# A change to a kernel

A Trainium2 kernel in raw Bass. Each change is traced through the code before it is run; then its result is given, and at the end why.

## The inputs

From the reference program:

~~~python
D_MODEL = 1024
BATCH = 1
SEQ = 256
DEPTH = 2
DEC_BATCH = 8
DEC_SEQ = 4
PAST_LEN = 2048
PAGE_SIZE = 128
MIX = D_MODEL
HEAD_DIM = 64
A_W = MIX // 4
B_W = (3 * MIX) // 8
C_W = MIX - A_W - B_W
A_DK = HEAD_DIM
A_DV = HEAD_DIM
A_HEADS = A_W // A_DV
B_BD = HEAD_DIM
B_BLOCKS = B_W // B_BD
C_DK = HEAD_DIM
C_DV = HEAD_DIM
C_HEADS = C_W // C_DV
LRU_C = 8.0
CONV_W = 4
CHUNK = 64
DN_CONV_CH = 2 * C_HEADS * C_DK + C_W
IN_SPLITS = (A_HEADS * A_DK, A_HEADS * A_DK, A_W, A_W, B_W, B_W,
             C_HEADS * C_DK, C_HEADS * C_DK, C_W, C_W, C_HEADS, C_HEADS)
N_IN = sum(IN_SPLITS)
PEER_HEADS = 8
PEER_DQ = 128
PEER_NKEYS = 128
PEER_TOPK = 16
PEER_N = PEER_NKEYS * PEER_NKEYS
PEER_BLOCK = 256
EPS = 1e-6
kernel_name = 'hymba_hgrn2_rglru_gdn_peer_step'
~~~

The reference program's inputs, by name, type and shape:

~~~text
x_prompt: float32 [1, 256, 1024]
x_sample: float32 [8, 4, 1024]
state_hgrn: float32 [2, 8, 4, 64, 64]
state_lru_h: float32 [2, 8, 384]
state_lru_conv: float32 [2, 8, 3, 384]
state_dn: float32 [2, 8, 6, 64, 64]
state_dn_conv: float32 [2, 8, 3, 1152]
c_prompt: float32 [1, 1024]
c_sample: float32 [8, 1024]
w_ada: float32 [2, 1024, 6144]
b_ada: float32 [2, 6144]
norm1_g: float32 [2, 1024]
norm2_g: float32 [2, 1024]
w_in: float32 [2, 1024, 3340]
lb_param: float32 [2, 256]
a_norm_g: float32 [2, 64]
lru_conv_w: float32 [2, 4, 384]
lru_conv_b: float32 [2, 384]
lru_wa: float32 [2, 6, 64, 64]
lru_ba: float32 [2, 384]
lru_wx: float32 [2, 6, 64, 64]
lru_bx: float32 [2, 384]
lru_L: float32 [2, 384]
dn_conv_w: float32 [2, 4, 1152]
dn_A_log: float32 [2, 6]
dn_dt_bias: float32 [2, 6]
dn_norm_g: float32 [2, 64]
w_out: float32 [2, 1024, 1024]
peer_wq: float32 [2, 1024, 1024]
peer_k1: float32 [2, 128, 64]
peer_k2: float32 [2, 128, 64]
peer_u: float32 [2, 16384, 1024]
peer_v: float32 [2, 16384, 1024]
final_norm_g: float32 [1024]
~~~

## The kernel

This version passes the check below. Parts that the changes do not touch are left out, as marked.

~~~python
from contextlib import ExitStack, contextmanager
import concourse.bass as bass
from concourse import mybir
F32 = mybir.dt.float32
BF16 = mybir.dt.bfloat16
F32R = mybir.dt.float32r
U32 = mybir.dt.uint32
ALU = mybir.AluOpType
ACT = mybir.ActivationFunctionType
AX = mybir.AxisListType.X
ds = bass.ds
P = 128
D = 1024
KD = D // P
# ... lines 15 to 17 left out
NP = 256
NB, NS = 8, 4
NT = NP + NB * NS
# ... lines 21 to 26 left out
RING = 3
PARTS = 3
# ... lines 29 to 36 left out
XRING = 4
HC = 8
COND = 32
T_BETA = 0
# ... lines 41 to 67 left out
SW = NP + NB * SS
# ... lines 69 to 104 left out
class Chain:
    def __init__(self, eng, sem, base=0):
        self.eng, self.sem, self.base, self.n = eng, sem, base, 0
    def __call__(self, ins):
        self.n += 1
        ins.then_inc(self.sem, 1)
        self.eng.wait_ge(self.sem, self.base + self.n)
class Steps:
    def __init__(self, eng, sem):
        self.eng, self.sem, self.n = eng, sem, 0
    def __call__(self, ins):
        self.n += 1
        ins.then_inc(self.sem, 1)
        return self.n
    def wait(self, n):
        self.eng.wait_ge(self.sem, n)
# ... lines 121 to 139 left out
def spread(ap, axis, n):
    ap = ap.unsqueeze(axis)
    shape = list(ap.shape)
    shape[axis] = n
    return ap.broadcast_to(shape)
def batched(ap):
    return ap.rearrange("p k (b s) -> p k b s", b=NB)
def clear(nc, sems):
    numbers = sorted(s.num for s in sems)
    first = 0
    for n in range(1, len(numbers) + 1):
        if n == len(numbers) or numbers[n] != numbers[n - 1] + 1:
            nc.sync.sem_clear(range(numbers[first], numbers[n - 1] + 1))
            first = n
@contextmanager
def signals(nc, m, names):
    ctx = ExitStack()
    m.stage += 1
    sems = {n: ctx.enter_context(nc.semaphore(f"{n}_of_{m.stage}")) for n in names.split()}
    clear_retired(nc, m)
    yield sems
    m.retired.append((ctx, sems))
def clear_retired(nc, m):
    for ctx, sems in m.retired:
        clear(nc, sems.values())
        ctx.close()
    m.retired.clear()
class Memory:
    def __init__(self, nc, ctx):
        self.retired, self.stage = [], 0
        def sb(name, shape, dtype=F32):
            return ctx.enter_context(nc.sbuf_tensor(name, shape, dtype))
        self.x = sb("x_res", [P, KD, NT])
        self.ring = sb("ring", [P, RING, D])
# ... lines 174 to 179 left out
        self.gain = sb("gain", [P, 2, KD, 1 + NB])
        self.cond = sb("cond", [P, KD, COND])
        self.rms = sb("rms", [P, NT])
# ... lines 183 to 193 left out
        self.loaded = [ctx.enter_context(nc.semaphore(f"tile_loaded{i}")) for i in range(RING)]
        self.fetched = [ctx.enter_context(nc.semaphore(f"row_fetched{i}")) for i in range(ROWS)]
        self.done = [ctx.enter_context(nc.semaphore(f"tile_done{i}")) for i in range(RING)]
        self.xloaded = [ctx.enter_context(nc.semaphore(f"extra_loaded{i}")) for i in range(XRING)]
        self.xdone = [ctx.enter_context(nc.semaphore(f"extra_done{i}")) for i in range(XRING)]
# ... lines 199 to 272 left out
    def wait_tile(self, eng, n):
        eng.wait_ge(self.loaded[n % RING], 16 * (n // RING + 1))
    def wait_done(self, eng, n):
        eng.wait_ge(self.done[n % RING], n // RING + 1)
def load_tiles(eng, m, stream, l, first, end):
    for n in range(first, end):
        if n >= RING:
            m.wait_done(eng, n - RING)
        eng.dma_start(m.ring[:, n % RING, :], stream[l, n, :, :]).then_inc(m.loaded[n % RING], 16)
def load_many(eng, m, stream, l, first, end):
    turns = (end - first) // RING
    with eng.Fori(0, turns) as g:
        for j in range(RING):
            n = first + j
            eng.wait_ge(m.done[n % RING], g + n // RING)
            eng.dma_start(m.ring[:, n % RING, :], stream[l, g * RING + n, :, :]).then_inc(m.loaded[n % RING], 16)
    load_tiles(eng, m, stream, l, first + turns * RING, end)
def scale_shift(steps, m, which, ready):
    v, shift = steps.eng, 3 * which * KD
# ... lines 292 to 294 left out
    for k in range(KD):
        hs = m.h[:, k, NP:NT].rearrange("p (b s) -> p b s", b=NB)
        steps.wait(at)
        gained = steps(v.tensor_tensor(hs, hs, spread(m.gain[:, which, k, 1:], 2, NS), ALU.mult))
# ... lines 299 to 302 left out
        steps.wait(gained)
        v.tensor_tensor(hs, hs, spread(m.mod[:, shift + k, 1:], 2, NS), ALU.add).then_inc(ready, 1)
# ... lines 305 to 308 left out
def residual(steps, m, which, k, psum, tmp, ready):
# ... lines 310 to 314 left out
    steps.wait(gated)
# ... lines 316 to 326 left out
def split_high(eng, m, s, first, g, j, half):
    t, q = first + j, 2 * j + half
    if half == 0:
        eng.wait_ge(m.loaded[t % RING], g * 16 + 16 * (t // RING + 1))
    eng.wait_ge(s["parts_used"], g * 2 * RING + (q + 1))
    eng.activation(m.parts[:, q % PARTS, 0, :], half_tile(m, t, half), ACT.Copy).then_inc(s["hi_ready"], 1)
def split_low(eng, m, s, first, g, j, half):
    t, q = first + j, 2 * j + half
    eng.wait_ge(s["hi_ready"], g * 2 * RING + (q + 1))
    eng.tensor_tensor(m.parts[:, q % PARTS, 1, :], half_tile(m, t, half), m.parts[:, q % PARTS, 0, :].bitcast(F32),
                      ALU.subtract).then_inc(m.done[t % RING] if half else s["lo_ready"], 1)
def wait_low(eng, m, s, first, g, j, half):
    t = first + j
    if half:
        eng.wait_ge(m.done[t % RING], g + (t // RING + 1))
    else:
        eng.wait_ge(s["lo_ready"], g * RING + (j + 1))
def each_tile(eng, first, end, body, ring=RING):
# ... lines 345 to 355 left out
def split_product(pe, m, s, first, g, j, hr, out, tokens, columns=None):
    for half in range(2):
        hi, lo = part(m, 2 * j + half, 0), part(m, 2 * j + half, 1)
        pe.wait_ge(s["hi_ready"], g * 2 * RING + (2 * j + half + 1))
# ... lines 360 to 369 left out
        mm.then_inc(s["parts_used"], 1)
# ... lines 371 to 377 left out
def load_extra(eng, m, extra, stream, l, e):
    if e >= XRING:
        eng.wait_ge(m.xdone[e % XRING], e // XRING)
    eng.dma_start(extra[:, e % XRING, :], stream[l, T_X + e, :, :]).then_inc(m.xloaded[e % XRING], 16)
def ada_tile(pe, m, extra, i, ps):
    if i % 2:
        e = i // 2
        pe.wait_ge(m.xloaded[e % XRING], 16 * (e // XRING + 1))
        ada_product(pe, m, i % KD, extra[:, e % XRING, :], ps).then_inc(m.xdone[e % XRING], 1)
    else:
        t = ring_tile(i)
        m.wait_tile(pe, t)
        ada_product(pe, m, i % KD, m.ring[:, t % RING, :], ps).then_inc(m.done[t % RING], 1)
# ... lines 391 to 397 left out
    for half in range(2):
# ... lines 399 to 404 left out
def copy_rows(act, m, s, rows, ps, n):
    e = (KD * n + KD - 1) // 2
    act.wait_ge(m.xdone[e % XRING], e // XRING + 1)
    act.activation(rows, ps[:, 0:2 * P], ACT.Copy).then_inc(s["rows_out"], 1)
def copy_columns(act, m, s, ps, n, done):
    act.wait_ge(s["cols_ready"], done)
# ... lines 411 to 414 left out
def norm_gain(link, m, which, norm=None):
    norm = m.par(("norm1", "norm2")[which]) if norm is None else norm
    scale = m.mod[:, (3 * which + 1) * KD:(3 * which + 2) * KD, :]
    link(link.eng.scalar_tensor_tensor(m.gain[:, which, :, :], scale, 1.0, spread(norm, 2, 1 + NB), ALU.add, ALU.mult))
def setup_block(nc, m, stream, x_in, c_in, keep_in):
    names = ("cond_loaded keep_loaded x_loaded cond_ready step squares_ready sums_ready root_ready rows_ready rows_out "
             "cols_ready cols_out")
    with signals(nc, m, names) as s, signals(nc, m, "ada_loaded0 ada_loaded1 ada_loaded2 ada_loaded3") as loaded, \
            nc.psum_tensor("ps_first", [P, 2, 512], F32) as ps, nc.psum_tensor("ps_sum", [P, 512], F32) as ps_sum, \
# ... lines 424 to 427 left out
        first = KD * SECTIONS.index(0)
        @block.sync
        def _(sp):
            sp.dma_start(m.x[:, :, :], x_in).then_inc(s["x_loaded"], 16)
            sp.dma_start(m.keep[:, :], keep_in).then_inc(s["keep_loaded"], 16)
            sp.dma_start(m.cond[:, :, :], c_in).then_inc(s["cond_loaded"], 16)
            for g in range(4):
                for i in range(share):
# ... lines 436 to 441 stand in the diff
            for k in range(KD):
                square_column(act, m, k, s["squares_ready"])
            act.wait_ge(s["sums_ready"], 1)
            act.wait_ge(s["keep_loaded"], 16)
            root_of_mean(act, m, ps_sum[:, 0:NT]).then_inc(s["root_ready"], 1)
            act.wait_ge(s["cond_loaded"], 16)
            act.activation(m.cond[:, :, :], m.cond[:, :, :], ACT.Silu).then_inc(s["cond_ready"], 1)
# ... lines 449 to 456 left out
        def _(pe):
            pe.wait_ge(s["keep_loaded"], 16)
            for k in range(KD):
                pe.wait_ge(s["squares_ready"], k + 1)
                mm = sum_column(pe, m, k, ps_sum[:, 0:NT])
            mm.then_inc(s["sums_ready"], 1)
            pe.wait_ge(s["cond_ready"], 1)
            for i in range(2):
                for k in range(KD):
                    a = i * KD + k
                    if a % share == 0:
                        pe.wait_ge(loaded[f"ada_loaded{a // share}"], 16 * share)
# ... lines 469 to 473 left out
        @block.vector
        def _(v):
            link = Chain(v, s["step"])
            v.wait_ge(s["root_ready"], 1)
            link(v.reciprocal(m.rms[:, :], m.rms[:, :]))
            v.wait_ge(s["cols_out"], 2)
            add_bias(link, m, 0, 2 * KD, m.first_bias)
# ... lines 481 to 488 stand in the diff
    with signals(nc, m, names) as s, nc.psum_tensor("ps_z", [P, 4, 512], F32) as ps_z, \
# ... lines 490 to 496 stand in the diff
                s["states_loaded"], 16)
            load_many(sp, m, stream, l, RING, T_LOCAL0 + RING)
            sp.wait_ge(s["mixc_loaded"], 16)
            sp.wait_ge(s["states_loaded"], 16)
        @block.scalar
        def _(act):
            act.sem_inc(s["parts_used"], PARTS)
            def high(k):
                act.wait_ge(s["scaled"], k + 1)
                act.activation(hr[:, 0, k, 0:NP], m.h[:, k, 0:NP], ACT.Identity, bias=shift[:, k, 0:1]).then_inc(s["h_hi"], 1)
            high(0)
            high(1)
            act.wait_ge(s["samples_scaled"], 1)
            act.activation(hr[:, 0, :, NP:NT], m.h[:, :, NP:NT], ACT.Copy).then_inc(s["samples_hi"], 1)
# ... lines 511 to 520 stand in the diff
                act.wait_ge(s["tok_turned"], 1)
                act.activation(m.tok[:, 0:2, :], tok_ps[:, 0:4 * C_HEADS].rearrange("p (t c) -> p t c", t=2), ACT.Copy)
                act.wait_ge(s["pads_ready"], 4)
                act.activation(m.tok[0:32, 2, :], tok_ps[0:32, 4 * C_HEADS:6 * C_HEADS], ACT.Copy).then_inc(s["tok_out"], 1)
            def silu(g):
                t = slice(3 * g, 3 * g + 3)
                act.wait_ge(s["conv_done"], g + 2)
                act.activation(m.qkv[:, t, 0:NP], m.yc[:, t, 0:NP], ACT.Silu).then_inc(s["qkv_ready"], 1)
                act.activation(batched(m.qkv[:, t, NP:NT]),
                               m.yc[:, t, XP:XW].rearrange("p k (b s) -> p k b s", b=NB)[:, :, :, 0:NS],
                               ACT.Silu).then_inc(s["qkv_ready"], 1)
            def squares(g):
                act.wait_ge(s["qkv_ready"], 2 * g + 2)
                act.activation(m.sq[:, 3 * g:3 * g + 3, :], m.qkv[:, 3 * g:3 * g + 3, :], ACT.Square)
            for t in range(1 + IN_TILES):
                for q in range(PARTS + 2 * t, min(PARTS + 2 * t + 2, 2 * (1 + IN_TILES))):
                    split_high(act, m, s, T_BETA, 0, q // 2, q % 2)
                if t == 0:
                    act.wait_ge(s["parts_used"], 2 + PARTS)
# ... lines 540 to 542 left out
                if n == SILU_AT:
                    act.wait_ge(s["soft_in"], 1)
                    act.activation(m.sp_w, m.sp_w, ACT.Exp, scale=-1.0)
                    act.activation(m.alog, m.par("a_log"), ACT.Exp).then_inc(s["soft_exp"], 1)
                act.wait_ge(s["parts_used"], 2 * (t + 1) + PARTS)
                src = ps_z[:, t % 4, 0:NT]
                if z in CONV_Z:
                    ext = m.xb[:, z - 8, :] if z < 14 else m.xc[:, z - 14, :]
                    act.activation(ext[:, CONV - 1:XP], src[:, 0:NP], ACT.Copy)
                    act.activation(ext[:, XP:XW].rearrange("p (b s) -> p b s", b=NB)[:, :, CONV - 1:],
                                   src[:, NP:NT].rearrange("p (b s) -> p b s", b=NB), ACT.Copy).then_inc(s["z_out"], 1)
                else:
                    f = ACT.Silu if z in SILU_Z else ACT.Sigmoid if z in SIGM_Z else ACT.Gelu_apprx_tanh if z in GELU_Z else ACT.Copy
                    slot = z if z < 8 else z - 3 if z < 14 else z - 12
                    act.activation(m.zact[:, slot, :], src, f).then_inc(s["z_out"], 1)
                if n == 0:
                    tokens()
                elif Z_ORDER[n] == SIGM_Z[-1]:
                    act.wait_ge(s["tok_out"], 1)
                    act.activation(m.beta[:, :, :], m.tok[:, :, 0:C_HEADS], ACT.Sigmoid)
                elif n in (SILU_AT, SILU_AT + 2, SILU_AT + 4):
                    silu((n - SILU_AT) // 2)
                elif n in (SILU_AT + 1, SILU_AT + 3):
                    squares((n - SILU_AT) // 2)
# ... lines 567 to 572 stand in the diff
                                 m.par(name).rearrange("p (k b s) -> p k b s", k=n, b=NB)).then_inc(s["pads_ready"], 1)
            pool.memset(m.xb[:, :, 0:CONV - 1], 0.0)
            pool.memset(m.xc[:, :, 0:CONV - 1], 0.0).then_inc(s["pads_ready"], 1)
            pool.memset(m.tok[:, 2, :], 0.0).then_inc(s["pads_ready"], 1)
# ... lines 577 to 583 stand in the diff
            def low(k):
# ... lines 585 to 611 stand in the diff
                for t in tiles:
                    src, tap = ext[:, t, k:k + YW], w[:, 4 * t + k:4 * t + k + 1]
                    if k:
                        v.wait_ge(s["conv_step"], count[0] - len(tiles) + 1)
                        i = v.scalar_tensor_tensor(y[:, t, 0:YW], src, tap, y[:, t, 0:YW], ALU.mult, ALU.add)
                    elif bias is None:
                        i = v.tensor_scalar(y[:, t, 0:YW], src, tap, None, ALU.mult)
                    else:
                        i = v.tensor_scalar(y[:, t, 0:YW], src, tap, bias[:, t:t + 1], ALU.mult, ALU.add)
                    count[0] += 1
                    i.then_inc(s["conv_step"], 1)
            nsp = B_TILES
            sp_in, sp_w, sp_s, sp_z, sp_p = m.sp_in, m.sp_w, m.sp_s, m.sp_z, m.sp_p
            def soft_in():
                v.wait_ge(s["tok_out"], 1)
# ... lines 627 to 630 left out
                v.tensor_tensor(sp_w, sp_w, sp_in, ALU.max).then_inc(s["soft_in"], 1)
            def soft_first():
                v.wait_ge(s["soft_exp"], 1)
# ... lines 634 to 649 left out
            for t in range(1, 1 + IN_TILES):
# ... lines 651 to 655 left out
                elif n == CONV_AT:
                    v.wait_ge(s["pads_ready"], 4)
                if 0 <= n - CONV_AT < 4 * CONV:
                    part, k = (n - CONV_AT) // CONV, (n - CONV_AT) % CONV
                    v.wait_ge(s["z_out"], 3 * part + 4)
# ... lines 661 to 664 left out
                    if k == CONV - 1:
                        v.wait_ge(s["conv_step"], count[0])
                        v.sem_inc(s["conv_done"], 1)
                if n == CONV_AT + CONV:
                    v.tensor_copy(m.xcb[:, :, 0:NP], m.yb[:, :, 0:NP])
                    v.tensor_copy(batched(m.xcb[:, :, NP:NT]),
                                  m.yb[:, :, XP:XW].rearrange("p k (b s) -> p k b s", b=NB)[:, :, :, 0:NS])
# ... lines 672 to 677 left out
                elif n == IN_TILES - 2:
                    soft_last()
        @block.tensor
        def _(pe):
            def turn_tokens():
                pe.wait_ge(s["z_out"], 1)
                for t in range(3):
                    n = min(P, NT - t * P)
# ... lines 686 to 692 stand in the diff
                    pe.wait_ge(s["z_out"], t - 3)
                if t == 2:
                    turn_tokens()
                split_product(pe, m, s, T_BETA, 0, t, hr, ps_z[:, t % 4, 0:NT], NT, s["h_lo"] if t == 0 else None)
def keep_busy(pe, m, out, n):
    operand = m.keep[:, 0:2 * P].bitcast(BF16)
    for _ in range(n):
        pe.matmul(out, operand[:, 0:P], operand, start=True, stop=True)
def blocks(x, sample, lo, hi):
    x, c = (x[:, :, NP:NT], NS) if sample else (x[:, :, 0:NP], HC)
    return x.rearrange("p a (n c) -> p a n c", c=c)[:, :, :, lo:hi]
def kinds(d):
    return (False, True) if d < NS else (False,)
def length(sample):
    return NS if sample else HC
# ... lines 708 to 711 left out
def local_block(nc, m, l, extra, stream, ps_mod):
    names = ("lb_ready lb_out f_ready since_ready pool_step kt_ready step gates_out a_ready root_in root_ready "
             "qk_sums qk_root qk_inverse qk_spread resets_ready outs_ready rows_out "
             "cols_ready cols_out")
    with signals(nc, m, names) as s, nc.psum_tensor("ps_q", [P, 7, 512], F32) as ps, nc.Block() as block:
# ... lines 717 to 741 left out
        def _(pe):
# ... lines 743 to 756 left out
            mm.then_inc(m.done[T_GATE % RING], 1)
# ... lines 758 to 769 left out
        def _(act):
# ... lines 771 to 787 left out
            act.activation(th[:, :, :], th[:, :, :], ACT.Sqrt, scale=-1.0).then_inc(s["root_ready"], 1)
# ... lines 789 to 825 left out
        def _(v):
            link = Chain(v, s["step"])
            v.tensor_tensor(lb, m.par("lb")[:, A_PAIRS:2 * A_PAIRS], m.par("lb")[:, 0:A_PAIRS], ALU.subtract).then_inc(
# ... lines 829 to 859 left out
            v.wait_ge(s["root_ready"], 1)
# ... lines 861 to 864 left out
            hs = hext[:, :, NP:SW].rearrange("p k (b s) -> p k b s", b=NB)
# ... lines 866 to 879 left out
def hgrn_block(nc, m, l, extra, stream, ps_mod):
# ... lines 881 to 887 left out
    with signals(nc, m, names) as s, nc.psum_tensor("ps_sums", [P, 3, 512], F32) as ps_sums, \
            nc.psum_tensor("ps_outer", [P, 4, 512], F32) as ps_outer, nc.Block() as block:
# ... lines 890 to 892 left out
        after = [f.take(BLOCKS, HD)]
# ... lines 894 to 959 left out
        def _(pe):
            def distance(d):
# ... lines 962 to 967 left out
                mm.then_inc(s["sums_ready"], 1)
# ... lines 969 to 995 left out
            def products(step):
                pe.wait_ge(s["vm_ready"], step + 1)
                for pair in range(A_PAIRS):
                    if step >= 2:
                        pe.wait_ge(s[f"after{pair}"], HALF * (step - 1))
# ... lines 1001 to 1053 left out
        def _(ve):
            steps = Steps(ve, s["step"])
            summed = {}
# ... lines 1057 to 1061 left out
            def values(d):
                ve.wait_ge(s["sums_ready"], d + 1)
# ... lines 1064 to 1070 left out
                for k in kinds(d):
                    tmp[k] = compact(prod_s if k else prod_p, k, d)
                    steps.wait(summed[k])
                    valued[k] = steps(ve.tensor_tensor(tmp[k], a[k], blocks(v, k, 0, length(k) - d), ALU.mult))
                for k in kinds(d):
                    steps.wait(valued[k])
# ... lines 1077 to 1084 left out
            steps.wait(steps.n)
# ... lines 1086 to 1109 left out
            steps.wait(last)
def flat(ap):
    return ap.rearrange("p a b -> p (a b)")
def delta_block(nc, m, l):
    H, C, G, LEVELS = C_HEADS, HD, 2, 6
# ... lines 1115 to 1120 left out
    with signals(nc, m, names) as s, nc.psum_tensor("ps_delta", [P, 8, 512], F32) as ps, nc.Block() as block:
# ... lines 1122 to 1181 left out
        def _(pe):
# ... lines 1183 to 1251 left out
            def x_first(g):
                pe.wait_ge(s["scaled"], g + 1)
# ... lines 1254 to 1259 left out
            def x_product(lv, g):
                pe.wait_ge(s["scaled"], 2 * lv + g + 1)
# ... lines 1262 to 1446 left out
            def chain(c):
# ... lines 1448 to 1554 left out
        def _(v):
# ... lines 1556 to 1561 left out
            for g in range(G):
                v.tensor_tensor(heads(negg[:, g, :]), spread(m.mix("neg"), 1, H), spread(ps[:, 6, 12 * g:12 * g + 6], 2, C),
                                ALU.subtract).then_inc(s["neg_ready"], 1)
# ... lines 1565 to 1582 left out
            for g in range(G):
# ... lines 1584 to 1586 left out
                mask(0, g).then_inc(s["scaled"], 1)
# ... lines 1588 to 1592 left out
            for g in range(G):
                v.wait_ge(s["scaled"], g + 1)
                v.tensor_tensor(two(um[:, g]), heads(cm[:, g, :]), eyes, ALU.add).then_inc(s["u_done"], 1)
            for g in range(G):
# ... lines 1597 to 1599 left out
                mask(1, g).then_inc(s["scaled"], 1)
# ... lines 1601 to 1665 left out
            for lv in range(1, LEVELS):
                if lv < LEVELS - 1:
                    for g in range(G):
                        v.wait_ge(s["x_ps"], 2 * (2 * (lv - 1) + g) + 2)
                        mask(lv + 1, g).then_inc(s["scaled"], 1)
# ... lines 1671 to 1715 left out
            def new_state(c):
                high = slice(C_PAIRS * C, H * C)
# ... lines 1718 to 1738 left out
def output_block(nc, m, l, hr, stream, small_out, state_out):
# ... lines 1740 to 1744 left out
    with signals(nc, m, names) as s, nc.psum_tensor("ps_w", [P, 8, 512], F32) as ps, nc.Block() as block:
# ... lines 1746 to 1750 left out
        def _(sp):
            load_tiles(sp, m, stream, l, T_OUT + RING, T_QUERY)
            sp.dma_start(small_out[l, :, :], m.outs[:, :]).then_inc(s["outs_saved"], 16)
            sp.dma_start(state_out[l, :, :], m.states.rearrange("p a b c -> p (a b c)")).then_inc(s["states_saved"], 16)
# ... lines 1755 to 1758 left out
        def _(act):
            act.activation(sq[:, 0:2, :], m.mixed[:, 0:2, :], ACT.Square).then_inc(s["squares_ready"], 1)
            act.activation(sq[:, 2:5, :], m.mixed[:, 5:8, :], ACT.Square).then_inc(s["squares_ready"], 1)
            act.wait_ge(s["sums_ready"], 1)
            act.activation(norm, ps[0:12, 4, 0:NT], ACT.Sqrt, bias=m.eps[0:12, :], scale=1.0 / HD).then_inc(s["root_ready"], 1)
            for k in range(KD):
                act.wait_ge(s["x_ready"], 2 * k + 2)
# ... lines 1766 to 1768 left out
            for k in range(KD):
                act.wait_ge(s["h_ready"], 2 * k + 2)
                act.activation(hr[:, 0, k, :], m.h[:, k, 0:NP], ACT.Copy).then_inc(s["h_hi"], 1)
# ... lines 1772 to 1779 left out
        def _(v):
            link = Chain(v, s["step"])
            v.wait_ge(s["root_ready"], 1)
            v.reciprocal(norm, norm).then_inc(s["inverse"], 1)
            def gated(n):
# ... lines 1785 to 1787 left out
                v.tensor_tensor(m.mixed[:, t, :], m.mixed[:, t, :], gate, ALU.mult).then_inc(s["normed"], 1)
# ... lines 1789 to 1796 left out
            steps = Steps(v, s["step"])
# ... lines 1798 to 1803 left out
            v.wait_ge(s["x_ready"], 2 * KD)
            v.wait_ge(s["root2"], 1)
            inverse = steps(v.reciprocal(m.rms[:, :], m.rms[:, :]))
            steps.wait(inverse)
# ... lines 1808 to 1810 left out
            for k in range(KD):
                v.wait_ge(s["h_hi"], k + 1)
                last = steps(v.tensor_tensor(hr[:, 1, k, :], m.h[:, k, 0:NP], hr[:, 0, k, :].bitcast(F32), ALU.subtract))
            steps.wait(last)
        @block.tensor
        def _(pe):
            def half_product(half, first, end):
                for i in range(first, end):
# ... lines 1819 to 1822 left out
                    if k in tiles:
                        pe.wait_ge(s["normed"], tiles.index(k) + 1)
# ... lines 1825 to 1829 left out
                    if i % 2:
                        mm.then_inc(m.done[t % RING], 1)
            pe.wait_ge(s["squares_ready"], 1)
            for n in range(5):
                if n == 2:
                    pe.wait_ge(s["squares_ready"], 2)
                mm = pe.matmul(ps[0:12, 4, 0:NT], m.mix("head_sum")[:, 12 * n:12 * n + 12], sq[:, n, :],
                               start=(n == 0), stop=(n == 4))
            mm.then_inc(s["sums_ready"], 1)
# ... lines 1839 to 1859 left out
            for k in range(KD):
# ... lines 1861 to 1869 left out
                mm.then_inc(m.done[t % RING], 1)
def experts_block(nc, m, l, hr, stream, spots_in):
# ... lines 1872 to 1877 left out
    with signals(nc, m, names) as s, nc.psum_tensor("ps_s", [P, 4, 512], F32) as ps_s, \
            nc.psum_tensor("ps_u", [P, RING, 512], F32) as ps_u, \
            nc.psum_tensor("ps_pick", [P, 512], F32) as ps_w, nc.Block() as block:
        @block.sync
        def _(sp):
            load_many(sp, m, stream, l, T_U + RING, T_U + SOFT)
            sp.wait_ge(s["found"], 3)
            sp.dma_start(m.spots.bitcast(F32), spots_in).then_inc(s["spots_loaded"], 16)
# ... lines 1886 to 1932 left out
        def _(act):
            act.sem_inc(s["act_out"], RING)
            act.sem_inc(s["parts_used"], PARTS)
# ... lines 1936 to 1939 left out
            def gelu(g, j):
                act.wait_ge(s["parts_used"], g * 2 * RING + (2 * (j + 1) + PARTS))
# ... lines 1942 to 1991 left out
        def _(v):
# ... lines 1993 to 2055 left out
            def second_half(g, j):
                v.wait_ge(s["lo_ready"], g * RING + (j + 1))
# ... lines 2058 to 2088 left out
def gates_block(nc, m, l, stream):
    GROUP = 4
    SETS = 4
# ... lines 2092 to 2094 left out
    BANKS = 2
# ... lines 2096 to 2100 left out
    with signals(nc, m, names) as s, \
            nc.sbuf_tensor("onehot", [P, 2, SETS, GROUP, P], F32) as onehot, \
            nc.psum_tensor("ps_d", [P, BANKS, GROUP, P], F32) as ps_d, \
            nc.psum_tensor("ps_next", [P, 512], F32) as ps_next, \
            nc.psum_tensor("ps_g", [P, SETS, GROUP, P], F32) as ps_g, nc.Block() as block:
# ... lines 2106 to 2118 left out
        def _(pe):
# ... lines 2120 to 2125 left out
            def gates(q):
                pe.wait_ge(s["weighted"], q + 1)
# ... lines 2128 to 2151 left out
        def _(pool):
            with pool.Fori(0, TURNS) as i:
                for g in range(STEP):
                    pool.wait_ge(s["gate_ps"], i * STEP + (g + 1))
                    pool.tensor_tensor(second[:, g % SETS, :, :], spread(m.iota, 1, GROUP),
                                       spread(tokens_of(m.second_key, i, g), 2, P),
                                       ALU.subtract).then_inc(s["distance_ready"], 1)
# ... lines 2159 to 2185 left out
        def _(v):
            v.sem_inc(s["first_ready"], SETS)
            v.sem_inc(s["weighted"], SETS)
# ... lines 2189 to 2195 left out
            def weigh(i, g):
                v.wait_ge(s["gate_ps"], i * STEP + (g + 1 + SETS))
                a = m.act[:, :, ds(i * SPOTS + g * GROUP, GROUP)]
                v.tensor_tensor(a, a, ps_g[:, g % SETS, :, :].rearrange("p t e -> p e t"), ALU.mult).then_inc(s["weighted"], 1)
            AHEAD = 2
            for g in range(AHEAD):
                onehots(0, g)
            with v.Fori(0, TURNS - 1) as i:
                for g in range(STEP):
                    onehots(i, g + AHEAD)
                    weigh(i, g)
            for g in range(STEP):
# ... lines 2208 to 2214 stand in the diff
    OPS = SLOTS // ROWS
    DOT = 2
    DOT_END = DOT + OPS
# ... lines 2218 to 2229 stand in the diff
            nc.Block() as block:
        spare = m.sel[:, 0:2, :, :].rearrange("p s t k -> p s (t k)")
        zeros, tmp = spare[:, 0, 0:NP].bitcast(BF16), spare[:, 1, 0:KD * NSAMP].rearrange("p (k t) -> p k t", k=KD)
        def column(g, j):
            return m.act[:, ds(g * VRING + j, 1), :].squeeze(1)
        def slot(j):
            if j < RING:
                n = T_V + j
                return m.ring[:, n % RING, :], m.loaded[n % RING], m.done[n % RING], n // RING
            return more[:, j - RING, :], s[f"loaded{j}"], s[f"done{j}"], 0
        def high(act, g, j, half):
            tile, loaded, _, base = slot(j)
            q = 2 * j + half
            if half == 0:
                act.wait_ge(loaded, g * 16 + 16 * (base + 1))
            act.wait_ge(s["parts_used"], g * 2 * VRING + (q + 1))
            act.activation(m.parts[:, q % PARTS, 0, :], tile[:, half * D // 2:(half + 1) * D // 2], ACT.Copy).then_inc(
                s["hi_ready"], 1)
        def low(v, g, j, half):
            tile, _, done, _ = slot(j)
            q = 2 * j + half
            v.wait_ge(s["hi_ready"], g * 2 * VRING + (q + 1))
            v.tensor_tensor(m.parts[:, q % PARTS, 1, :], tile[:, half * D // 2:(half + 1) * D // 2],
                            m.parts[:, q % PARTS, 0, :].bitcast(F32), ALU.subtract).then_inc(done if half else s["lo_ready"], 1)
        def low_is_there(pe, g, j, half):
            _, _, done, base = slot(j)
            if half:
                pe.wait_ge(done, g + (base + 1))
            else:
                pe.wait_ge(s["lo_ready"], g * VRING + (j + 1))
# ... lines 2260 to 2266 left out
        def _(sp):
            def load(g, j):
                tile, loaded, done, base = slot(j)
                sp.wait_ge(done, g + base)
                sp.dma_start(tile, stream[l, g * VRING + (T_V + j), :, :]).then_inc(loaded, 16)
            for j in range(RING, VRING):
                tile, loaded, _, _ = slot(j)
                sp.dma_start(tile, stream[l, T_V + j, :, :]).then_inc(loaded, 16)
            with sp.Fori(1, TURNS) as g:
                for j in range(VRING):
# ... lines 2277 to 2282 stand in the diff
            for n in range(4):
                pe.matmul(bank(n), zeros[:, 0:P], zeros[:, :], start=True, stop=False)
            def tile(g, j):
                pe.wait_ge(s["act_hi"], g * VRING + (j + 1))
                for half in range(2):
                    q = (2 * j + half) % PARTS
                    hi, lo = part(m, q, 0), part(m, q, 1)
                    pe.wait_ge(s["hi_ready"], g * 2 * VRING + (2 * j + half + 1))
                    for side in range(2):
                        if side and half == 0:
                            pe.wait_ge(s["act_lo"], g * VRING + (j + 1))
# ... lines 2294 to 2300 left out
                    mm.then_inc(s["parts_used"], 1)
            each_tile(pe, 0, VRING * (TURNS - 1), tile, VRING)
            pe.wait_ge(s["samples_ready"], 1)
            for k in range(KD):
                mm = pe.matmul(ps_m[:, NSAMP * k:NSAMP * (k + 1)], m.tokens[:, k * P:(k + 1) * P], m.folded,
                               start=True, stop=True)
            mm.then_inc(s["samples_summed"], 1)
            each_tile(pe, VRING * (TURNS - 1), NKEYS, tile, VRING)
            for n in range(4):
                pe.matmul(bank(n), zeros[:, 0:P], zeros[:, :], start=False, stop=True).then_inc(s["summed"], 1)
            for k in range(KD):
                pe.wait_ge(s["squares_ready"], k + 1)
                mm = sum_column(pe, m, k, ps_n[:, 0:NT])
            mm.then_inc(s["sums_ready"], 1)
        @block.scalar
        def _(act):
            act.sem_inc(s["parts_used"], PARTS)
            def tile(g, j):
                act.wait_ge(s["parts_used"], g * 2 * VRING + (2 * j + PARTS - 2 * AHEAD + 2))
                act.activation(act_parts[:, j % AHEAD, 0, :], column(g, j), ACT.Copy).then_inc(s["act_hi"], 1)
# ... lines 2321 to 2323 left out
            act.wait_ge(s["dots_ready"], 1)
            act.activation(m.dot, m.dot, ACT.Gelu_apprx_tanh).then_inc(s["act_ready"], 1)
            each_tile(act, VRING * DOT_END, NKEYS, tile, VRING)
            act.activation(m.rms[:, 0:1], m.eps, ACT.Sqrt).then_inc(s["root_loaded"], 1)
            act.wait_ge(s["root_loaded"], 1)
            for k in range(KD):
                act.wait_ge(s["x_ready"], k + 2)
                square_column(act, m, k, s["squares_ready"])
            act.wait_ge(s["sums_ready"], 1)
            root_of_mean(act, m, ps_n[:, 0:NT]).then_inc(s["root_ready"], 1)
        @block.gpsimd
        def _(pool):
            def tile(g, j):
                pool.wait_ge(s["act_hi"], g * VRING + (j + 1))
                pool.tensor_tensor(act_parts[:, j % AHEAD, 1, :], column(g, j), act_parts[:, j % AHEAD, 0, :].bitcast(F32),
                                   ALU.subtract).then_inc(s["act_lo"], 1)
# ... lines 2340 to 2356 left out
        def _(v):
            steps = Steps(v, s["step"])
            v.memset(zeros[:, :], 0.0).then_inc(s["zeroed"], 1)
# ... lines 2360 to 2381 left out
            v.sem_inc(s["dots_ready"], 1)
            v.memset(m.tokens, 0.0).then_inc(s["weighted"], 1)
            each_tile(v, VRING * DOT_END, VRING * ADD, tile, VRING)
            v.wait_ge(s["act_ready"], 1)
            v.tensor_tensor(m.dot, m.dot, m.weight, ALU.mult).then_inc(s["weighted"], 1)
            v.wait_ge(s["weighted"], 2)
            each_tile(v, VRING * ADD, VRING * ADD_END, tile_add, VRING)
            v.wait_ge(s[f"row_used{ROWS - 1}"], 2 * OPS)
            v.sem_inc(s["samples_ready"], 1)
            each_tile(v, VRING * ADD_END, VRING * TURNS, tile, VRING)
            v.wait_ge(s["samples_summed"], 1)
            gate = 5 * KD
            gated = steps(v.tensor_tensor(batched(tmp), batched(ps_m[:, 0:KD * NSAMP].rearrange("p (k t) -> p k t", k=KD)),
                                          spread(m.mod[:, gate:gate + KD, 1:], 3, NS), ALU.mult))
            steps.wait(gated)
            v.tensor_tensor(m.x[:, :, NP:NT], m.x[:, :, NP:NT], tmp[:, :, :], ALU.add).then_inc(s["x_ready"], 1)
            scale, shift = m.mod[:, KD:2 * KD, :], m.mod[:, 0:KD, :]
            biased = steps(v.tensor_tensor(scale, scale, spread(m.par("b_ada")[:, KD:2 * KD], 2, 1 + NB), ALU.add))
            v.tensor_tensor(shift, shift, spread(m.par("b_ada")[:, 0:KD], 2, 1 + NB), ALU.add)
            steps.wait(biased)
            v.scalar_tensor_tensor(m.gain[:, 0, :, :], scale, 1.0, spread(m.par("norm1"), 2, 1 + NB), ALU.add, ALU.mult)
            each_tile(v, VRING * TURNS, NKEYS, tile, VRING)
            for k in range(KD):
                v.wait_ge(s["summed"], k // 2 + 1)
# ... lines 2406 to 2411 stand in the diff
        def _(v):
            for k in range(KD):
                v.scalar_tensor_tensor(m.h[:, k, :], m.x[:, k, :], m.par("final")[:, k:k + 1], m.rms[:, :],
                                       ALU.mult, ALU.mult).then_inc(s["y_ready"], 1)
        @block.sync
        def _(sp):
            for q in range(4):
                k = slice(2 * q, 2 * q + 2)
# ... lines 2420 to 2431 stand in the diff
            with nc.psum_tensor("ps_mod", [P, 512], F32) as ps_mod, \
                    nc.sbuf_tensor("extra_ring", [P, XRING, D], F32) as extra:
                local_block(nc, m, l, extra, stream, ps_mod)
                hgrn_block(nc, m, l, extra, stream, ps_mod)
            delta_block(nc, m, l)
            with nc.sbuf_tensor("h_parts", [P, 2, KD, NP], F32R) as hr:
# ... lines 2438 to 2449 stand in the diff
    f = np.float32
    def cols(w):
        n = w.shape[2] // P
        return w.reshape(DEPTH, KD, P, n, P).transpose(0, 3, 2, 1, 4).reshape(DEPTH, n, P, D)
    stream = np.zeros((DEPTH, TILES, P, D), f)
    for n, section in enumerate(SECTIONS):
        rows = a["w_ada"].reshape(DEPTH, KD, P, 6, D)[:, :, :, section]
        stream[:, [ada_index(KD * n + k) for k in range(KD)]] = np.roll(rows, -1, 0) if section < 2 else rows
    stream[:, T_IN:T_LOCAL0] = cols(a["w_in"][:, :, :IN_TILES * P])[:, Z_ORDER]
    stream[:, T_BETA].reshape(DEPTH, P, KD, P)[:, :, :, :12] = \
        a["w_in"][:, :, IN_TILES * P:].reshape(DEPTH, KD, P, 12).transpose(0, 2, 1, 3)
    gate = stream[:, T_GATE].reshape(DEPTH, P, 8, P)
# ... lines 2462 to 2466 left out
    out = a["w_out"].reshape(DEPTH, KD, P, 2, D // 2)[:, OUT_K].reshape(DEPTH, KD // 2, 2, P, 2, D // 2)
    stream[:, T_OUT:T_QUERY] = out.transpose(0, 4, 1, 3, 2, 5).reshape(DEPTH, KD, P, D)
    stream[:, T_QUERY:T_U] = a["peer_wq"].reshape(DEPTH, KD, P, D)
    stream[:, T_U:T_V] = a["peer_u"].reshape(DEPTH, NKEYS, NKEYS, KD, P).transpose(0, 2, 4, 3, 1).reshape(DEPTH, NKEYS, P, D)
    stream[:, T_V:T_X] = a["peer_v"].reshape(DEPTH, NKEYS, NKEYS, D).transpose(0, 2, 1, 3)
# ... lines 2472 to 2525 left out
    tok = np.arange(NB * NS) // NS
# ... lines 2527 to 2531 left out
    const("head_sum", heads_of.reshape(P, -1))
    const("head_spread", heads_of.transpose(2, 1, 0).reshape(12, -1))
# ... lines 2534 to 2537 left out
    spots[SPOTS] = -np.arange(P)
    spots = (spots.reshape(P, -1).view(np.uint32) >> 16).astype(np.uint16).view(f)
    def heads(v, n):
        return v.reshape(DEPTH, NB, n, 2, HD, HD).transpose(0, 3, 4, 2, 1, 5).reshape(DEPTH, P, -1)
    state = np.concatenate([heads(a["state_hgrn"], A_PAIRS), heads(a["state_dn"], C_PAIRS)], 2)
    x = np.concatenate([a["x_prompt"].reshape(NP, D), a["x_sample"].reshape(NB * NS, D)], 0)
    c = np.concatenate([a["c_prompt"], a["c_sample"], np.zeros((COND - 1 - NB, D), f)], 0)
# ... lines 2545 to 2551 stand in the diff
    y = r["y"].transpose(2, 1, 0).reshape(NT, D)
    so = {k: r["small_out"][:, :, a:b] for k, (a, b) in OUTS.items()}
    st = r["state_out"].reshape(DEPTH, 2, HD, A_PAIRS + C_PAIRS, 1 + NB, HD).transpose(0, 4, 3, 1, 2, 5)
    def heads(b0, b1, q0, q1):
        v = st[:, b0:b1, q0:q1]
        return np.ascontiguousarray(v.reshape(DEPTH, b1 - b0, 2 * (q1 - q0), HD, HD))
    def conv(v, n, nb):
        return np.ascontiguousarray(v.reshape(DEPTH, P, n, nb, 3).transpose(0, 3, 4, 2, 1).reshape(DEPTH, nb, 3, n * P))
    def vec(v, nb):
        return np.ascontiguousarray(v.reshape(DEPTH, P, B_TILES, nb).transpose(0, 3, 2, 1).reshape(DEPTH, nb, B_TILES * P))
    ap, cp = A_PAIRS, A_PAIRS + C_PAIRS
    return (np.ascontiguousarray(y[:NP].reshape(1, NP, D)), np.ascontiguousarray(y[NP:].reshape(NB, NS, D)),
# ... lines 2564 to 2577 left out
~~~

## The check

Each version is built for the chip and then run in the instruction-level simulator with its race detector on. The run must end, and the outputs must be finite and agree with the reference within bounds. A version can fail by a data race, a semaphore race, a deadlock, NaN or inf, wrong values, a read of memory that it has not written, or a refusal by the build. The simulator fills memory that was never written with NaN and refuses most reads of bytes that still belong to an earlier tile. The race detector takes semaphore waits and drains, with what follows from them, as order. Queue order serves between TensorE's matmuls and transposes, except in the row-tile case below; on another engine it does not order a compute instruction's write after an earlier compute instruction's read, whatever the distance. It also counts as data races, when nothing orders them, two engines on one PSUM bank and 32-partition quadrant, reads included; two matmuls from different row tiles of one tiling mode into one bank and quadrant; and two Pool instructions in which different Q7 cores both read or both write the same 16 partitions, the cores being counted from each operand's start partition. A wait on an engine's compute instruction covers its earlier compute instructions. Most reads of SBUF or PSUM bytes last written under another tensor's name are refused, padding included.

## Change 1, to the kernel above

~~~diff
--- before.py
+++ after.py
@@ -436,6 +436,7 @@
                     a = g * share + i
                     sp.dma_start(tiles[:, a, :], stream[DEPTH - 1, ada_index(first + a), :, :]).then_inc(
                         loaded[f"ada_loaded{g}"], 16)
+            load_tiles(sp, m, stream, 0, 0, RING)
         @block.scalar
         def _(act):
             act.wait_ge(s["x_loaded"], 16)
@@ -481,8 +482,8 @@
             norm_gain(link, m, 0, m.first_norm)
 def project_block(nc, m, l, hr, stream, small_in, mixc_in, state_in):
     names = ("small_loaded mixc_loaded states_loaded "
-             "scaled samples_scaled samples_hi samples_lo step chain z_out tok_turned tok_out pads_ready hi_ready lo_ready "
-             "parts_used h_hi h_lo conv_step conv_done soft_in soft_exp qkv_ready")
+             "scaled samples_scaled samples_hi samples_lo chain z_out tok_turned tok_out pads_ready hi_ready lo_ready "
+             "pool_step parts_used h_hi h_lo conv_step conv_done soft_in soft_exp qkv_ready")
     SILU_AT = len(Z_ORDER) - len(SILU_Z)
     tok_rows = m.square[0:2 * C_HEADS, 0, :]
     shift, gain = m.mod[:, 0:KD, :], m.gain[:, 0, :, :]
@@ -490,7 +491,6 @@
             nc.psum_tensor("ps_tok", [P, 512], F32) as tok_ps, nc.Block() as block:
         @block.sync
         def _(sp):
-            load_tiles(sp, m, stream, l, 0, RING)
             sp.dma_start(m.small[:, :], small_in[l, :, :]).then_inc(s["small_loaded"], 16)
             sp.dma_start(m.mixc[:, :], mixc_in).then_inc(s["mixc_loaded"], 16)
             sp.dma_start(m.state0[:, :, :, :].rearrange("p a b c -> p (a b c)"), state_in[l, :, :]).then_inc(
@@ -511,10 +511,12 @@
             high(2)
             high(3)
             split_high(act, m, s, T_BETA, 0, 0, 0)
-            for k in range(KD // 2, KD):
-                high(k)
-            for q in range(1, PARTS):
-                split_high(act, m, s, T_BETA, 0, q // 2, q % 2)
+            high(4)
+            high(5)
+            split_high(act, m, s, T_BETA, 0, 0, 1)
+            high(6)
+            high(7)
+            split_high(act, m, s, T_BETA, 0, 1, 0)
             def token_rows():
                 act.activation(tok_rows, ps_z[0:2 * C_HEADS, 0, 0:NT], ACT.Copy).then_inc(s["z_out"], 1)
             def tokens():
@@ -567,6 +569,15 @@
             act.wait_ge(s["z_out"], 1 + IN_TILES)
         @block.gpsimd
         def _(pool):
+            link = Chain(pool, s["pool_step"])
+            hs = m.h[:, :, NP:NT]
+            link(pool.tensor_tensor(hs, m.x[:, :, NP:NT], spread(m.rms[:, NP:NT], 1, KD), ALU.mult))
+            link(pool.tensor_tensor(batched(hs), batched(hs), spread(gain[:, :, 1:], 3, NS), ALU.mult))
+            pool.tensor_tensor(batched(hs), batched(hs), spread(shift[:, :, 1:], 3, NS), ALU.add).then_inc(s["samples_scaled"], 1)
+            pool.wait_ge(s["samples_hi"], 1)
+            pool.tensor_tensor(hr[:, 1, :, NP:NT], hs, hr[:, 0, :, NP:NT].bitcast(F32), ALU.subtract).then_inc(s["samples_lo"], 1)
+            for half in range(2):
+                split_low(pool, m, s, T_BETA, 0, 0, half)
             pool.wait_ge(s["small_loaded"], 16)
             for ext, name, n in ((m.xb, "lru_conv", B_TILES), (m.xc, "dn_conv", 9)):
                 pool.tensor_copy(ext[:, :, XP:XW].rearrange("p k (b s) -> p k b s", b=NB)[:, :, :, 0:CONV - 1],
@@ -577,7 +588,6 @@
             pool.wait_ge(s["pads_ready"], 4)
         @block.vector
         def _(v):
-            steps = Steps(v, s["step"])
             def scaled(k):
                 v.scalar_tensor_tensor(m.h[:, k, 0:NP], m.x[:, k, 0:NP], gain[:, k, 0:1], m.rms[:, 0:NP],
                                        ALU.mult, ALU.mult).then_inc(s["scaled"], 1)
@@ -585,27 +595,14 @@
                 v.wait_ge(s["h_hi"], k + 1)
                 v.scalar_tensor_tensor(hr[:, 1, k, 0:NP], m.h[:, k, 0:NP], shift[:, k, 0:1],
                                        hr[:, 0, k, 0:NP].bitcast(F32), ALU.add, ALU.subtract).then_inc(s["h_lo"], 1)
-            hs = m.h[:, :, NP:NT]
-            normed = steps(v.tensor_tensor(hs, m.x[:, :, NP:NT], spread(m.rms[:, NP:NT], 1, KD), ALU.mult))
             scaled(0)
-            steps.wait(normed)
-            gained = steps(v.tensor_tensor(batched(hs), batched(hs), spread(gain[:, :, 1:], 3, NS), ALU.mult))
             scaled(1)
-            steps.wait(gained)
-            v.tensor_tensor(batched(hs), batched(hs), spread(shift[:, :, 1:], 3, NS), ALU.add).then_inc(s["samples_scaled"], 1)
             scaled(2)
             low(0)
-            scaled(3)
-            low(1)
-            v.wait_ge(s["samples_hi"], 1)
-            v.tensor_tensor(hr[:, 1, :, NP:NT], hs, hr[:, 0, :, NP:NT].bitcast(F32), ALU.subtract).then_inc(s["samples_lo"], 1)
-            for k in range(2, KD):
+            for k in range(1, KD):
                 if k + 2 < KD:
                     scaled(k + 2)
                 low(k)
-                if k == KD // 2 - 1:
-                    split_low(v, m, s, T_BETA, 0, 0, 0)
-            split_low(v, m, s, T_BETA, 0, 0, 1)
             link = Chain(v, s["chain"])
             count = [0]
             def conv(y, ext, tiles, k, w, bias=None):
@@ -686,7 +683,7 @@
                     mm = pe.matmul(tok_ps[0:n, 12 * t:12 * t + 12], tok_rows[:, t * P:t * P + n], m.ident[0:12, 0:12],
                                    start=True, stop=True)
                 mm.then_inc(s["tok_turned"], 1)
-            keep_busy(pe, m, ps_z[:, 3, :], 15)
+            keep_busy(pe, m, ps_z[:, 3, :], 10)
             pe.wait_ge(s["samples_lo"], 1)
             for t in range(1 + IN_TILES):
                 if t >= 4:
@@ -2208,7 +2205,10 @@
                 if g + AHEAD < STEP:
                     onehots(TURNS - 1, g + AHEAD)
                 weigh(TURNS - 1, g)
-def combine_block(nc, m, l, stream, u_rows):
+COMBINE = ("step zeroed summed hi_ready lo_ready parts_used act_hi act_lo x_ready squares_ready sums_ready root_loaded "
+           "root_ready samples_ready samples_summed loaded3 loaded4 loaded5 done3 done4 done5 "
+           "row_used0 row_used1 row_used2 row_used3 dots_ready act_ready weighted")
+def combine_block(nc, m, l, s, stream, u_rows, lead):
     AHEAD = 2
     assert VRING % AHEAD == 0 and 2 * VRING % PARTS == 0 and VRING == 2 * RING
     TURNS = NKEYS // VRING
@@ -2218,12 +2218,8 @@
     ADD = DOT_END + 1
     ADD_END = ADD + OPS
     assert ADD_END < TURNS
-    names = ("step zeroed summed hi_ready lo_ready parts_used act_hi act_lo x_ready squares_ready sums_ready root_loaded "
-             "root_ready samples_ready samples_summed loaded3 loaded4 loaded5 done3 done4 done5 "
-             "row_used0 row_used1 row_used2 row_used3 "
-             "dots_ready act_ready weighted")
-    with signals(nc, m, names) as s, \
-            nc.psum_tensor("ps_n", [P, 512], F32) as ps_n, nc.psum_tensor("ps_m", [P, 512], F32) as ps_m, \
+    clear_retired(nc, m)
+    with nc.psum_tensor("ps_n", [P, 512], F32) as ps_n, nc.psum_tensor("ps_m", [P, 512], F32) as ps_m, \
             nc.psum_tensor("ps_y", [P, KD, NP], F32) as ps, \
             nc.sbuf_tensor("act_parts", [P, AHEAD, 2, NP], F32R) as act_parts, \
             nc.sbuf_tensor("more_ring", [P, RING, D], F32) as more, \
@@ -2277,6 +2273,12 @@
                     load(g, j)
             for j in range(NKEYS % VRING):
                 load(TURNS, j)
+            sp.wait_ge(s["summed"], 1)
+            sp.wait_ge(s["x_ready"], 2)
+            sp.wait_ge(s["squares_ready"], 1)
+            clear(nc, m.loaded + m.done + m.xloaded + m.xdone)
+            for n in range(RING):
+                sp.dma_start(m.ring[:, n, :], lead[l, n, :, :]).then_inc(m.loaded[n], 16)
         @block.tensor
         def _(pe):
             pe.wait_ge(s["zeroed"], 1)
@@ -2406,6 +2408,7 @@
                 residual_prompt(v, m, 1, k, ps[:, k, :], s["x_ready"])
             v.wait_ge(s["root_ready"], 1)
             steps.wait(steps(v.reciprocal(m.rms[:, :], m.rms[:, :])))
+    m.retired.append((ExitStack(), s))
 def final_block(nc, m, y_out):
     with signals(nc, m, "y_ready saved") as s, nc.Block() as block:
         @block.vector
@@ -2420,12 +2423,14 @@
                 sp.wait_ge(s["y_ready"], 2 * q + 2)
                 sp.dma_start(y_out[:, k, :], m.h[:, k, :]).then_inc(s["saved"], 16)
             sp.wait_ge(s["saved"], 64)
-def build(nc, stream, u_rows, spots_in, small_in, mixc_in, keep_in, state_in, x_in, c_in, y_out, small_out, state_out):
+            for n in range(RING):
+                sp.wait_ge(m.loaded[n], 16)
+def build(nc, stream, u_rows, spots_in, small_in, mixc_in, keep_in, state_in, x_in, c_in, lead, y_out, small_out, state_out):
     with ExitStack() as ctx:
         m = Memory(nc, ctx)
         setup_block(nc, m, stream, x_in, c_in, keep_in)
-        clear_retired(nc, m)
-        nc.all_engine_barrier()
+        combine = {n: ctx.enter_context(nc.semaphore(f"{n}_of_combine")) for n in COMBINE.split()}
+        m.retired.append((ExitStack(), combine))
         with nc.Fori(0, DEPTH, hint_back_edge=True) as l:
             with nc.sbuf_tensor("x_parts", [P, 2, KD, NT], F32R) as hr:
                 project_block(nc, m, l, hr, stream, small_in, mixc_in, state_in)
@@ -2438,12 +2443,10 @@
                 output_block(nc, m, l, hr, stream, small_out, state_out)
                 experts_block(nc, m, l, hr, stream, spots_in)
             gates_block(nc, m, l, stream)
-            combine_block(nc, m, l, stream, u_rows)
-            clear_retired(nc, m)
-            clear(nc, m.loaded + m.done + m.xloaded + m.xdone)
-            nc.all_engine_barrier()
+            combine_block(nc, m, l, combine, stream, u_rows, lead)
         final_block(nc, m, y_out)
         clear_retired(nc, m)
+        clear(nc, m.loaded)
         nc.all_engine_barrier()
 def host_layout(a):
     import numpy as np
@@ -2545,7 +2548,8 @@
     return {"stream": stream, "u_rows": a["peer_u"].reshape(-1, D),
             "spots": spots, "small": small, "mixc": mixc, "keep": keep, "state": np.ascontiguousarray(state),
             "x": np.ascontiguousarray(x.reshape(NT, KD, P).transpose(2, 1, 0)),
-            "c": np.ascontiguousarray(c.reshape(COND, KD, P).transpose(2, 1, 0))}
+            "c": np.ascontiguousarray(c.reshape(COND, KD, P).transpose(2, 1, 0)),
+            "lead": np.roll(stream[:, 0:RING], -1, 0)}
 OUTPUTS = {"y": (P, KD, NT), "small_out": (DEPTH, P, OUTS_W), "state_out": (DEPTH, P, STATE_W)}
 def host_outputs(r):
     import numpy as np
~~~

### Trace

1. Hunks in order.
 - setup sync: appended `load_tiles(sp, m, stream, 0, 0, RING)`, ring slots 0..2, `m.loaded[0..2]`.
 - project names: `step` out, `pool_step` in.
 - project sync: the opening ring load is removed.
 - scalar: `high(4..7)` interleaved with `split_high` for q=1 and q=2.
 - gpsimd: sample normalisation of `m.h[:, :, NP:NT]`, the sample low part in `hr[:, 1]`, and `split_low` of tile 0, both halves (`parts` slots 0 and 1, `lo_ready`, `done[0]`).
 - vector: those same operations are removed.
 - tensor: `keep_busy` 15 to 10.
 - combine: semaphores become permanent (`COMBINE`); sync gets a tail of three waits, a clear and three loads from `lead`.
 - final: waits on `loaded`.
 - build: two barriers and some clears removed; combine sems queued in `m.retired`.
 - host: `lead`, a rolled copy of tiles 0..2.

2. Ring loads. Setup puts `stream[0, 0..2]` into slots 0..2 and raises each `loaded` to 16. In project, `split_high` for t=0 waits `loaded[0] >= 16`. `load_many` starts at n=3 with `done[0] >= 0 + 1`. Counts match. For l=0 combine loads `lead[0]`, which `np.roll(..., -1, 0)` makes `stream[1, 0:3]`; for l=1 it is `stream[0]`, unused. `sp.wait_ge(m.loaded[n], 16)` in the final block drains those loads, and the last clear follows. The dictionary order ending `x`, `c`, `lead` agrees with the `build` arguments.

3. Is the clear in combine's tail ordered with every wait and increment on `loaded` and `done`? `loaded` waits are in `high` on scalar, and all precede `square_column`, so `squares_ready >= 1` covers them. `done` increments are in `low` on vector; `x_ready` reaches 1 with the sample add and 2 with `residual_prompt` k=0, after `each_tile(v, VRING * TURNS, NKEYS, ...)`. PE's `done` waits precede the `summed` matmul. Sync's own waits are earlier on its queue. The same three waits cover the scalar and vector reads of the ring before the DMA overwrites it. `xloaded`/`xdone` belong to earlier blocks. This closes with `sp.wait_ge(s["x_ready"], 2)` and its neighbours.

4. Do the removed barriers expose a semaphore reuse? The passing code clears a stage's semaphores on sync directly after its Block, which shows that a Block's end orders the engines. Combine's semaphores are now held by `ctx`, so no other stage shares their numbers. They are cleared at project's `signals` on each trip, because `m.retired.append((ExitStack(), combine))` precedes the loop, and in `final_block` after it. Gates' numbers are cleared by `clear_retired(nc, m)` before combine's Block, so the next trip's project finds them at zero behind that Block's end. Setup's numbers are freed only after project has taken its own; the repeated clear on trip 2 hits values already zero. No collision appears here.

5. Pool operands. `m.x`, `m.rms`, `gain`, `shift`, `m.h` and `hr` are all SBUF; the Trainium skill on GPSIMD bars only PSUM. The first two operations each wait through `Chain`; the third raises `samples_scaled`; scalar copies and raises `samples_hi`; Pool waits for that before subtracting; PE waits `samples_lo`. All operands start at partition 0, so each Q7 core keeps its own 16 partitions. `m.rms` and `m.gain` were finished in the preceding block. Ordered.

6. Vector order: `scaled(0)`, `scaled(1)`, `scaled(2)`, `low(0)`, then k=1 gives `scaled(3)`, `low(1)`, to k=5 `scaled(7)`, `low(5)`, then `low(6)`, `low(7)`. Scalar needs `scaled` up to 4 before its first tile split. `high(0)`, `high(1)` and then `samples_scaled` come from vector and Pool separately. `low(1)` needs `h_hi` 2, already reachable; `low(2)` needs `high(2)`, which comes after scalar's sample copy, which depends only on Pool. There is no cycle.

7. `parts` slots under two writers. Pool writes low slots 0 and 1 (q=0, 1). Vector's next writes there are q=3 and q=4, whose `hi_ready` 4 and 5 come after `parts_used` 4 and 5, that is after PE read slots 0 and 1. The bytes are ordered, if PE truly waited for Pool's low part.

8. Does that wait identify Pool? `split_low` ends `.then_inc(m.done[t % RING] if half else s["lo_ready"], 1)`. For tile 0 half 0 the incrementer is now Pool. Tiles from 1 on stay with vector, whose loop is `for t in range(1, 1 + IN_TILES)`; its first lines (651 to 655) are left out, but no other printed place splits tile 1, and its half 0 raises the same `lo_ready`. PE's `wait_low` for tile 0 half 0 is `lo_ready >= 0 * RING + 1 = 1`; for tile 1 half 0 it is 2.

9. What must happen before vector's tile 1 half 0, q=2? Its wait is `hi_ready >= 3`. Scalar issues q=2 in the prologue as `split_high(act, m, s, T_BETA, 0, 1, 0)`; that needs `loaded[1] >= 16` and `parts_used >= 3`, met at once by `act.sem_inc(s["parts_used"], PARTS)`. So it does not depend on PE's tile 0. Vector's earlier waits are `h_hi` 1..8, all from scalar. Through scalar's wait on `samples_scaled`, vector follows Pool's third operation only. Pool still has the wait on `samples_hi`, the sample subtract and then `split_low` q=0. Nothing printed makes vector wait for `samples_lo` or Pool's q=0.

10. Consequence: vector may raise `lo_ready` from 0 to 1 for tile 1 while Pool's q=0 low part is unwritten. PE's wait for 1 passes, and PE may read slot 0's low part before or during Pool's write. Before the change both increments came from one in-order engine, vector, with q=0 before q=2, so 1 could only mean tile 0. Does PE's `samples_lo` wait save it? It covers the subtract, which precedes `split_low` on Pool, so no. Does `done[0]` save it? That is waited for half 1, after half 0's use. The `done` semaphores stay single-writer per value: `done[0]` goes 1 by Pool at q=1 and 2 by vector at tile 3, whose `hi_ready` follows PE's use of tile 0.

11. Timing may favour Pool, as vector has sixteen operations of 256 elements before q=2. That is not an order by semaphore, and between these two engines the detector accepts only waits and drains, with what follows from them.

12. The rest: fewer `keep_busy` matmuls write the same bank and alter no data; printed project code no longer names `s["step"]`; nothing shows a space problem. The one finding is `lo_ready` having two unordered incrementers, Pool and vector, for a wait at 1. It is met at the first trip of project. The possible data race on `parts` slot 0 follows from the same ambiguity, so the forecast is a semaphore race, resting on vector's unseen loop head adding no wait on Pool.

Verdict before the run: it fails with a semaphore race (chance of passing: 14 in 100).

### Result

The version failed with a semaphore race.

~~~text
SemaphoreRace: DVE (I-594) increments semaphore 175:lo_ready_of_3 from 1 to 2 and is not ordered after PE (I-875)'s wait for it >= 1, which can be met by Pool (I-557) (incremented it to 1) and also by this update: on hardware the wait may pass after either.
~~~

## Trying a fix

Step 10 found this fault: Pool (I-557) raises `lo_ready` to 1 for tile 0, PE (I-875) waits for 1, and DVE (I-594), at its first tile split, is ordered after neither. Vector must wait for Pool's increment first; Pool keeps its moved work.

~~~diff
--- before.py
+++ after.py
@@ -604,4 +604,5 @@
                     scaled(k + 2)
                 low(k)
+            v.wait_ge(s["lo_ready"], 1)
             link = Chain(v, s["chain"])
             count = [0]
~~~

Until vector passes the new wait only Pool can raise `lo_ready`, so DVE's increment to 2 follows the one that PE's wait counts. Pool's half 0 needs only scalar's `samples_hi` and first `hi_ready`, whose inputs vector issues before the wait, so no cycle arises. The later use of `done[0]` already follows PE's use of tile 0. The remaining risk is a fault behind this one: the removed barriers, the early ring clear or left-out lines. Chance of passing: 84 in 100.

The patched version passed the check.

The run confirms that the wait removes the reported race and that no fault it hid shows; the patched version was not run on a chip. It cures the fault and keeps the move to Pool. "whose inputs vector issues before the wait" is not exact: `samples_scaled` comes from Pool, whose first three operations wait for nothing of vector's in this block, so there is still no cycle. Vector can no longer pass this point before Pool's half 0 is done. The wait could also stand just before `for t in range(1, 1 + IN_TILES):`, or Pool's half could have its own semaphore, with the counts that PE waits for changed to match.

## Why change 1 failed

The rule is the message's: an increment that a wait did not count but that could also meet it must be ordered after that wait, or after the increments that it counted. Before the change vector's own order protected these lines.

A run on a chip could go wrong too: the Trainium skill's big-picture page says engines run independently and synchronise only through semaphores, so PE could multiply an unwritten low part. Whether vector ever wins there is not run.

The trace in hindsight. The forecast was right. Steps 8 to 10 hold and decided it. Recounted: sixteen vector operations (eight `scaled`, eight `low`) precede q=2, and slots 0 and 1 are next written at q=3 and q=4 behind `parts_used` 4 and 5. Steps 8 and 9 rested on the left-out head of vector's tile loop; the message, naming a DVE update from 1 to 2 that can also meet PE's wait for 1, settles that doubt. The possible race on `parts` slot 0 is the same ambiguity; the patched version lacks it, since 1 then implies Pool's write.

To carry over. When part of a loop's work moves to another engine, list every counting semaphore that both engines now raise, and check for each wait on it that every increment the wait does not count is ordered after that wait, or after the increments that it counts.
